# A change to a kernel

A Trainium2 kernel in raw Bass. Each change is traced through the code before it is run; then its result is given, and at the end why.

## The inputs

From the reference program:

~~~python
D_MODEL = 1024
BATCH = 1
SEQ = 512
DEPTH = 1
GRID_W = 64
CTX_LEN = 256
RET_HEADS = 4
RET_DK = D_MODEL // RET_HEADS
RET_DV = 2 * D_MODEL // RET_HEADS
RET_CHUNK = 128
DIFF_DH = 64
DIFF_HEADS = D_MODEL // (2 * DIFF_DH)
DIFF_DV = 2 * DIFF_DH
Q_BLOCK = 128
N_EXPERTS = 32
TOP_K = 4
D_FF = D_MODEL
SWIGLU_LIMIT = 7.0
SWIGLU_ALPHA = 1.702
MOE_BLOCK = 128
ROPE_BASE = 10000.0
EPS = 1e-6
RET_QK_W = RET_HEADS * RET_DK
RET_V_W = RET_HEADS * RET_DV
DIFF_QK_W = DIFF_HEADS * 2 * DIFF_DH
DIFF_V_W = DIFF_HEADS * DIFF_DV
IN_SPLITS = (RET_QK_W, RET_QK_W, RET_V_W, RET_V_W, DIFF_QK_W, DIFF_QK_W, DIFF_V_W, D_MODEL, D_MODEL)
IN_COLS = sum(IN_SPLITS)
kernel_name = "hybrid_retention_diffattn_moe_dit_block"
_drawn_inputs = setup_inputs
def setup_inputs(seed: int = 0) -> dict:
    key = jax.random.key(seed)
    ks = jax.random.split(key, 32)
    f32 = jnp.float32
    nrm = lambda k, shape, s: jax.random.normal(k, shape, f32) * s
    decay_base = jnp.asarray(np.log(2.0 ** (5 + np.arange(RET_HEADS)) - 1.0), f32)
    return {
        "x": nrm(ks[0], (BATCH, SEQ, D_MODEL), 1.0),
        "c": nrm(ks[1], (BATCH, D_MODEL), 1.0),
        "ctx": nrm(ks[2], (BATCH, CTX_LEN, D_MODEL), 1.0),
        "c_ctx": nrm(ks[3], (D_MODEL,), 1.0),
        "norm1_g": 1.0 + nrm(ks[4], (DEPTH, D_MODEL), 0.1),
        "norm2_g": 1.0 + nrm(ks[5], (DEPTH, D_MODEL), 0.1),
        "w_mod": nrm(ks[6], (DEPTH, D_MODEL, 6 * D_MODEL), 0.5 * D_MODEL ** -0.5),
        "b_mod": nrm(ks[7], (DEPTH, 6 * D_MODEL), 0.02),
        "w_in": nrm(ks[8], (DEPTH, D_MODEL, IN_COLS), D_MODEL ** -0.5),
        "ret_decay_logit": decay_base[None, None, :] + nrm(ks[9], (DEPTH, 2, RET_HEADS), 0.1),
        "ret_norm_g": 1.0 + nrm(ks[10], (DEPTH, RET_HEADS, RET_DV), 0.1),
        "diff_q_norm_g": 1.0 + nrm(ks[11], (DEPTH, DIFF_DH), 0.1),
        "diff_k_norm_g": 1.0 + nrm(ks[12], (DEPTH, DIFF_DH), 0.1),
        "diff_lambda": nrm(ks[13], (DEPTH, 4, DIFF_DH), 0.1),
        "diff_norm_g": 1.0 + nrm(ks[14], (DEPTH, DIFF_DV), 0.1),
        "w_br_ret": nrm(ks[15], (DEPTH, RET_V_W, D_MODEL), RET_V_W ** -0.5),
        "w_br_diff": nrm(ks[16], (DEPTH, DIFF_V_W, D_MODEL), DIFF_V_W ** -0.5),
        "w_out": nrm(ks[17], (DEPTH, D_MODEL, D_MODEL), D_MODEL ** -0.5),
        "router_w": nrm(ks[18], (DEPTH, D_MODEL, N_EXPERTS), D_MODEL ** -0.5),
        "router_b": nrm(ks[19], (DEPTH, N_EXPERTS), 0.01),
        "exp_w1": nrm(ks[20], (DEPTH, N_EXPERTS, D_MODEL, 2 * D_FF), D_MODEL ** -0.5),
        "exp_b1": nrm(ks[21], (DEPTH, N_EXPERTS, 2 * D_FF), 0.02),
        "exp_w2": nrm(ks[22], (DEPTH, N_EXPERTS, D_FF, D_MODEL), D_FF ** -0.5),
        "exp_b2": nrm(ks[23], (DEPTH, N_EXPERTS, D_MODEL), 0.02),
    }
def setup_inputs(seed=0):
    import zlib
    import numpy as np
    out = dict(_drawn_inputs(seed))
    spreads = {}
    factors = {'ret_norm_g': 3.147,
     'diff_q_norm_g': 5.822,
     'diff_k_norm_g': 6.012,
     'diff_lambda': 8.0,
     'diff_norm_g': 2.776,
     'router_b': 4.099,
     'exp_b1': 8.0,
     'exp_b2': 8.0}
    for name, (base, spread) in spreads.items():
        noise = np.random.default_rng([zlib.crc32(name.encode()), seed]).standard_normal(out[name].shape)
        drawn = base * np.exp(spread * noise) if base else spread * noise
        out[name] = __import__('jax').numpy.asarray(drawn.astype(out[name].dtype))
    for name, factor in factors.items():
        out[name] = (out[name] * factor).astype(out[name].dtype)
    return out
~~~

## The kernel

This version passes the check below. Parts that the changes do not touch are left out, as marked.

~~~python
from contextlib import ExitStack
import concourse.bass as bass
from concourse import mybir
F32 = mybir.dt.float32
F32R = mybir.dt.float32r
BF16 = mybir.dt.bfloat16
I32 = mybir.dt.int32
U32 = mybir.dt.uint32
ALU = mybir.AluOpType
ACT = mybir.ActivationFunctionType
AX = mybir.AxisListType
P = 128
D = 1024
KC = D // P
L = 512
LT = L // P
C = 256
CT = C // P
T = L + C
TT = T // P
COL = 512
KH = 4
# ... lines 23 to 27 left out
DK = D // RET_HEADS
# ... lines 29 to 31 left out
DH = 64
HG = 4
# ... lines 34 to 37 left out
ALPHA = 1.702
# ... lines 39 to 52 left out
C_ID = 0
# ... lines 54 to 58 left out
C_IOTA = C_ROPE_D + LT * 2 * DH
# ... lines 60 to 70 left out
A_PROB = 0
A_AT = 3072
A_OY, A_DV, A_DQT, A_DKT = 4608, 5632, 8704, 10752
# ... lines 74 to 79 left out
A_BSRC, A_BR = 1024, 0
A_GAP = 13312
A_RT = 15872
A_EW = 10240
A_XG, A_Y, A_GS, A_TH, A_AC = 0, 1024, 2048, 3072, 9216
MOD_A = 2 * D // COL
MOD_BEFORE = {3: (4, 5, 6), 4: (7,), 5: (8,), 6: (9,), 7: (10,)}
def mod_bank(c):
    return c if c < MOD_A else 6 + c % 2
# ... lines 89 to 94 stand in the diff
    return j if isinstance(i, int) and i == 0 else i * MOE_N - (MOE_N - FIRST) + j
def rounds(i, j):
    return j // ERAW if isinstance(i, int) and i == 0 else i * (MOE_N // ERAW) + (j - (MOE_N - FIRST)) // ERAW
def gb_bank(n):
    return (6, 7, 2, 3, 4, 5)[n % 6]
def raw_slot(i, j):
    return j % ERAW if isinstance(i, int) and i == 0 else (j - (MOE_N - FIRST)) % ERAW
class Steps:
    def __init__(self, eng, sem, base=0):
        self.eng, self.sem, self.base, self.k = eng, sem, base, 0
    def did(self, ins):
        ins.then_inc(self.sem, 1)
        self.k += 1
    def wait(self):
        self.eng.wait_ge(self.sem, self.base + self.k)
def build(nc, a, scratch):
    mod_d, h2_d, list_d, acc_d, accr_d = scratch
    ctx = ExitStack()
    with ctx:
        def sb(name, shape, dt=F32):
            return ctx.enter_context(nc.sbuf_tensor(name, shape, dt))
        def sem(name):
            return ctx.enter_context(nc.semaphore(name))
        cst = sb("cst", [P, N_CONST])
        raw = sb("raw", [P, NRAW, KH, COL])
        whi = sb("whi", [P, NSPL, KH, COL], F32R)
        wlo = sb("wlo", [P, NSPL, KH, COL], F32R)
        hhi = sb("hhi", [P, KC, T], F32R)
        hlo = sb("hlo", [P, KC, T], F32R)
        yhi = sb("yhi", [P, KH, L], F32R)
        ylo = sb("ylo", [P, KH, L], F32R)
        ar = sb("ar", [P, A_WORDS])
        cc = sb("cc", [P, KC, 2])
        ct = sb("ct", [P, KC, 2])
        mcols = sb("mcols", [P, 5, KC])
        ones = sb("ones", [P, 16])
        ss = sb("ss", [P, 16])
        sm = sb("sm", [P, 16])
        rs = sb("rs", [P, 16])
        rs2 = sb("rs2", [P, 8])
        half = sb("half", [P, 16])
        hsc = sb("hsc", [P, RET_HEADS, 8])
        hs = sb("hs", [P, 8])
        gqk = sb("gqk", [P, 2, DH])
        dng = sb("dng", [P, 1])
        lam = sb("lam", [P, 8])
        nmx = sb("nmx", [P, 2, 2])
# ... lines 142 to 148 stand in the diff
            n = 1
            for s in shape:
                n *= s
            v = ar[:, off:off + n]
            if len(shape) == 1:
                return v
            names = "abc"[:len(shape)]
            return v.rearrange("p (%s) -> p %s" % (" ".join(names), " ".join(names)),
                               **{names[k]: shape[k] for k in range(len(shape) - 1)})
        ps = ctx.enter_context(nc.psum_tensor("ps", [P, 8, 512], F32))
        psf = ps[:, :, :].rearrange("p b n -> p (b n)")
        ident = cst[:, C_ID:C_ID + P]
# ... lines 161 to 229 left out
        p_done = sem("p_done")
        a_done = sem("a_done")
        at_turned = sem("at_turned")
        at_out = sem("at_out")
        ov_done = sem("ov_done")
        ob_out = sem("ob_out")
        ob_sum = sem("ob_sum")
        ob_rstd = sem("ob_rstd")
        yd_done = sem("yd_done")
        yd_turned = sem("yd_turned")
        yd_hi = sem("yd_hi")
        yd_lo = sem("yd_lo")
        bd_done = sem("bd_done")
# ... lines 243 to 348 left out
        def act_gate(act, hi, used, base, done, after=None):
            per = 0
            for cg in range(2):
# ... lines 352 to 354 left out
                for f in range(4):
# ... lines 356 to 358 left out
                    act.activation(F(A_TMP if base == GA0 else A_OY, 2, 512)[:, c % 2, :], ps[:, c, :],
                                   ACT.Tanh, scale=0.5).then_inc(gg_tanh, 1)
# ... lines 361 to 364 left out
        def bias_thirds(dve, tl, bias, c):
# ... lines 366 to 369 left out
            cols = slice(c * 1024, (c + 1) * 1024)
# ... lines 371 to 381 left out
        def dve_gate(dve, lo, base, done, summed=None, low=None):
# ... lines 383 to 385 left out
            for cg in range(2):
                lo(base, per, 0, 2 * cg + 1)
                lo(base, per, 0, 2 * cg + 2)
                for f in range(4):
# ... lines 390 to 396 left out
                    V.scalar_tensor_tensor(out=acc[:, c, :],
                                           in0=F(A_TMP if base == GA0 else A_OY, 2, 512)[:, c % 2, :], scalar=1.0,
                                           in1=acc[:, c, :], op0=ALU.add, op1=ALU.mult).then_inc(gg_out, 1)
# ... lines 400 to 406 left out
        def _(sp):
# ... lines 408 to 431 left out
            def ret_head(h, js):
                for j in js:
                    if j < 2:
                        load(w_in[:, bass.ds(h * DK + (RQ, RK)[j], DK)].rearrange("(k p) n -> p k n", p=P),
                             RET0, RET_N, h, j, cols=DK)
# ... lines 437 to 463 left out
            for off, src in ((A_GFB, mod_d[0:1, 5 * D:6 * D]), (A_GAB, mod_d[0:1, 2 * D:3 * D]),
                             (A_A2B, mod_d[0:1, 4 * D:5 * D]), (A_SH2B, mod_d[0:1, 3 * D:4 * D]),
                             (A_HT, a["norm2_g"])):
                sp.dma_start(F(off, D), src.broadcast_to((P, D))).then_inc(vec2, 16)
# ... lines 468 to 476 left out
            sp.dma_start(rb[:, :], a["router_b"].broadcast_to((P, N_EXPERTS))).then_inc(rw_loaded, 16)
# ... lines 478 to 533 left out
        def _(pool):
            st = Steps(pool, pool_pre)
            pool.dma_start(cst[:, :], a["consts"]).then_inc(s_const, 16)
            pool.dma_start(F(A_BMOD, 6 * D)[0:2, :], a["b_mod"].broadcast_to((2, 6 * D))).then_inc(s_bmod, 16)
            pool.dma_start(mcols[:, 4, :], a["norm1_g"].rearrange("o (k p) -> p (o k)", p=P),
                           allow_slow_non_contiguous=True).then_inc(s_small, 16)
            pool.dma_start(lgx[:, :], a["ret_decay_logit"].rearrange("o n -> o n").broadcast_to((P, 8))).then_inc(s_small, 16)
# ... lines 541 to 543 left out
            pool.dma_start(gqk[:, 0, :], a["diff_q_norm_g"].broadcast_to((P, DH))).then_inc(s_small, 16)
            pool.dma_start(gqk[:, 1, :], a["diff_k_norm_g"].broadcast_to((P, DH))).then_inc(s_small, 16)
            pool.dma_start(dng[:, :], a["diff_norm_g"].rearrange("o p -> p o"),
                           allow_slow_non_contiguous=True).then_inc(s_small, 16)
            pool.dma_start(lamt[:, :, :].rearrange("p a b -> p (a b)"),
                           a["diff_lambda"].broadcast_to((P, 4 * DH))).then_inc(s_small, 16)
# ... lines 550 to 571 left out
            rstd(ss[:, 0:TT], TT, D, st).then_inc(x_rstd, 1)
# ... lines 573 to 576 left out
            with pool.Fori(0, RET_HEADS) as h:
                pool.wait_ge(o_sq, at(h, LT, LT))
                rstd(ss[:, 0:LT], LT, DV, Steps(pool, pool_r, h)).then_inc(o_rstd, 1)
# ... lines 580 to 582 left out
            with pool.Fori(0, GROUPS) as g:
                for t in range(LT + TT):
# ... lines 585 to 590 left out
                    rstd(ss[:, 0:8], 8, DH, Steps(pool, pool_d, at(g, PD, t)), out=rs[:, 0:8] if t % 2 else rs2[:, 0:8]).then_inc(q_rstd, 1)
                for t in range(LT):
                    pool.wait_ge(ob_sum, at(g, LT, t + 1))
                    rstd(ss[:, 8:12], HG, 2 * DH, Steps(pool, pool_d, at(g, PD, LT + TT + t)),
                         out=rs[:, 8:12]).then_inc(ob_rstd, 1)
            pool.wait_ge(m_lo, KC)
            pool.memset(allone, 1.0).then_inc(ones_made, 1)
            for t in range(LT):
                pool.wait_ge(n2_sq, t + 1)
                rstd(ss[:, t:t + 1], 1, D, Steps(pool, pool_t, t), out=rs[:, t:t + 1], m0=t).then_inc(n2_rstd, 1)
# ... lines 601 to 616 left out
            pool.tensor_copy(sel[0:96, :], eye3[:, 0:1].broadcast_to((96, P))).then_inc(sel_ready, 1)
# ... lines 618 to 641 left out
            def scatter(i):
                pool.wait_ge(y_out, i * 2 + 2)
                hold()
                pool.indirect_dma_start(acc_d, bass.IndirectOffsetOnAxis(ap=cur[:, 0:1], axis=0),
                                        F(A_Y, D), None, compute_op=ALU.add).then_inc(y_added, 16)
# ... lines 647 to 669 left out
        def _(act):
            def hi(base, per, i, j):
# ... lines 672 to 675 left out
                act.activation(whi[:, j % NSPL, :, :], raw[:, s, :, :], ACT.Copy).then_inc(hi_made, 1)
# ... lines 677 to 681 left out
            act.activation(ct[:, :, :], cc[:, :, :], ACT.Tanh, scale=0.5).then_inc(c_tanh, 1)
# ... lines 683 to 685 left out
            for t in range(TT):
# ... lines 687 to 689 left out
                act.activation(F(A_SQ, D), F(A_X, TT, D)[:, t, :], ACT.Square,
                               accum_out=ss[:, t:t + 1]).then_inc(x_sq, 1)
# ... lines 692 to 698 left out
            for k in range(KC):
                act.wait_ge(h_turned, k + 1)
                act.activation(hhi[:, k, 0:L], ps[:, 2 * (k % 3), :], ACT.Identity,
                               bias=mcols[:, 0, k:k + 1], scale=mcols[:, 1, k:k + 1]).then_inc(h_hi, 1)
                act.activation(hhi[:, k, L:T], ps[:, 2 * (k % 3) + 1, 0:C], ACT.Identity,
                               bias=mcols[:, 2, k:k + 1], scale=mcols[:, 3, k:k + 1]).then_inc(h_hi, 1)
# ... lines 705 to 711 left out
            with act.Fori(0, RET_HEADS) as h:
# ... lines 713 to 715 left out
                act.activation(F(A_DEC, 1536)[:, WIN:WIN + 640], cst[:, C_WIN + 256:C_WIN + WIN], ACT.Exp,
                               scale=hs[:, 0:1], bias=hs[:, 2:3]).then_inc(r_exp, 1)
                act.activation(F(A_TMP, 1024)[:, 0:640], cst[:, C_WIN + 256:C_WIN + WIN], ACT.Exp,
                               scale=hs[:, 1:2], bias=hs[:, 3:4]).then_inc(r_exp, 1)
# ... lines 720 to 723 left out
                for f in range(4):
                    act.activation(rawqk[:, f, :], ps[:, f, :], ACT.Copy,
                                   scale=DK ** -0.5 if f < 2 else 1.0).then_inc(qk_out, 1)
                act.activation(F(A_KT, 2, T)[:, :, L:T], ps[:, 4, :].rearrange("p (c n) -> p c n", c=2),
                               ACT.Copy).then_inc(qk_out, 1)
# ... lines 729 to 731 left out
                for t in range(TT):
                    act.activation(F(A_V, TT, DV)[:, t, :], ps[:, (5 + t) % 8, :], ACT.Copy).then_inc(v_out, 1)
# ... lines 734 to 736 left out
                for t in range(LT):
                    act.activation(F(A_GATE, LT, DV)[:, t, :], ps[:, 3 + t, :], ACT.Tanh,
                                   scale=0.5).then_inc(g_tanh, 1)
                for t in range(LT):
# ... lines 741 to 743 left out
                    act.activation(F(A_TMP, L), ps[:, (5 + t) % 8, :], ACT.Square,
                                   accum_out=ss[:, t:t + 1]).then_inc(o_sq, 1)
                for c in range(4):
                    act.wait_ge(yt_done, at(h, LT, LT))
                    act.activation(yhi[:, c, :], ps[:, 1 + c, :], ACT.Identity,
                                   scale=hs[:, 4 + c:5 + c]).then_inc(yt_hi, 1)
# ... lines 750 to 754 left out
            with act.Fori(0, GROUPS) as g:
# ... lines 756 to 758 left out
                rawt = F(A_PROB, TT, 512)
                def tile_out(n, bank):
                    act.activation(rawt[:, n % TT, :], ps[:, bank, :], ACT.Copy).then_inc(q_raw, 1)
# ... lines 762 to 767 left out
                for t in range(TT):
                    n = LT + t
                    if n >= TT:
                        q = n - TT
                        act.wait_ge(q_turned, at(g, LT + TT, q + 1))
                        act.activation(F(A_DQT, HG, L)[:, :, q * P:(q + 1) * P],
                                       ps[:, 2 + q % 2, :].rearrange("p (c n) -> p c n", c=HG),
                                       ACT.Copy).then_inc(q_out, 1)
                    tile_out(n, (4 + t) % 8)
                def k_turned(t):
                    act.wait_ge(q_turned, at(g, LT + TT, LT + t + 1))
                    act.activation(F(A_DKT, HG, T)[:, :, t * P:(t + 1) * P],
                                   ps[:, 2 + t % 2, :].rearrange("p (c n) -> p c n", c=HG),
                                   ACT.Copy).then_inc(q_out, 1)
# ... lines 782 to 787 left out
                for t in range(TT):
                    act.activation(F(A_DV, TT, 512)[:, t, :], ps[:, (4 + t) % 8, :],
                                   ACT.Copy).then_inc(dv_out, 1)
                k_turned(TT - 1)
                hi(*B, 7)
                NU = LT * HG
                def softmax(u, s):
                    act.wait_ge(mx_done, at(g, NU, u + 1))
                    act.activation(F(A_PROB, 2, 2, T)[:, u % 2, s, :],
                                   psf[:, (u % 2) * 1536 + s * T:(u % 2) * 1536 + (s + 1) * T],
# ... lines 798 to 830 stand in the diff
            act.wait_ge(accr_stored, 16)
            act.dma_start(F(A_ACC2, 4096), accr_d).then_inc(accr_back, 16)
            def merged_high(c):
                act.wait_ge(m_sum, c + 1)
                if c == KH:
                    act.wait_ge(w_used, OUT0 - RET0)
                act.activation(mhi[c], F(A_ACC, KC, L)[:, c, :], ACT.Copy, scale=0.5).then_inc(m_hi, 1)
            act_gate(act, hi, used, GB0, 8, merged_high)
            for j in range(2, 4):
                hi(OUT0, 0, 0, j)
            for t in range(LT):
# ... lines 842 to 844 left out
                act.activation(F(A_ACC2, D), F(A_XN, LT, D)[:, t, :], ACT.Square,
                               accum_out=ss[:, t:t + 1]).then_inc(n2_sq, 1)
            act.wait_ge(n2_sq, LT)
            def gate_exp(t):
                act.wait_ge(g_arg, t + 1)
                act.activation(gate[:, t, :], topv[:, t, 4:8], ACT.Exp,
                               accum_out=gsum[:, t, 0:1]).then_inc(g_exp, 1)
            for t in range(LT):
                for q in range(2):
                    act.wait_ge(h2_turned, 2 * t + q + 1)
                    act.activation(F(A_H2T, KC, L)[:, 4 * q:4 * q + 4, t * P:(t + 1) * P],
                                   ps[:, q, :].rearrange("p (c n) -> p c n", c=4), ACT.Copy).then_inc(h2_out, 1)
# ... lines 857 to 859 left out
            def hi_e(i, j):
# ... lines 861 to 866 left out
                act.activation(e_whi[j % ESPL], e_raw[s], ACT.Copy).then_inc(e_hi, 1)
            xthi = yhi[:, 0:2, :].rearrange("p a (k n) -> p (a k) n", n=P)
            acthi = ylo[:, 0:2, :].rearrange("p a (k n) -> p (a k) n", n=P)
            def x_high(n):
                for q in range(2):
                    act.wait_ge(xt_turned, n * 2 + q + 1)
                    act.activation(xthi[:, 4 * q:4 * q + 4, :], ps[:, q, :].rearrange("p (c n) -> p c n", c=4),
                                   ACT.Copy).then_inc(xt_hi, 1)
            def tanh(i, hf):
                act.wait_ge(glu_min, i * 2 + hf + 1)
                act.activation(F(A_TH, 2, COL)[:, hf, :], F(A_GS, 2, COL)[:, hf, :], ACT.Tanh,
                               scale=0.5 * ALPHA).then_inc(glu_tanh, 1)
            def act_high(i):
                for hf in range(2):
                    act.wait_ge(act_turned, i * 2 + hf + 1)
                    act.activation(acthi[:, 4 * hf:4 * hf + 4, :], ps[:, hf, :].rearrange("p (c n) -> p c n", c=4),
                                   ACT.Copy, scale=0.5).then_inc(act_hi, 1)
            def give_y(i, last):
                act.wait_ge(cur_ready, i + 1)
                act.wait_ge(e_used, last + 1)
                for c in range(2):
                    act.activation(F(A_Y, D)[:, c * COL:(c + 1) * COL], ps[:, 6 + c, :], ACT.Copy,
                                   scale=cur[:, 1:2].bitcast(F32)).then_inc(y_out, 1)
# ... lines 890 to 903 left out
            act.activation(denseT, ps[0:N_EXPERTS, 1, :], ACT.Copy).then_inc(dense_out, 1)
            for t in range(LT):
                rows_out = F((A_Y, A_GS, A_TH, A_AC)[t], D)
                for c in range(2):
                    act.wait_ge(gb_done, 2 * LT if t == LT - 1 else 2 * t + c + 1)
                    act.activation(rows_out[:, c * COL:(c + 1) * COL], ps[:, gb_bank(2 * t + c), :],
                                   ACT.Copy).then_inc(gb_out, 1)
# ... lines 911 to 933 left out
        def _(dve):
# ... lines 935 to 958 left out
            V.tensor_reduce(lam[:, 0:2], lamt[:, 0:4:2, :], AX.X, ALU.add).then_inc(r_arg, 1)
# ... lines 960 to 995 left out
            def mod_row(c):
                dve.wait_ge(mod_used, 2 * c + 2)
                V.tensor_tensor(bm[0:2, c, :], ps[0:2, mod_bank(c), :], bm[0:2, c, :], ALU.add).then_inc(mod_rows, 1)
# ... lines 999 to 1007 left out
            V.scalar_tensor_tensor(out=mcols[:, 3, :], in0=mcols[:, 3, :], scalar=1.0, in1=mcols[:, 4, :],
                                   op0=ALU.add, op1=ALU.mult).then_inc(mod_vec, 1)
# ... lines 1010 to 1030 left out
            with dve.Fori(0, RET_HEADS) as h:
# ... lines 1032 to 1042 left out
                V.tensor_tensor(dec[:, 0:WIN], dec[:, 0:WIN], F(A_TMP, 1024)[:, 0:WIN], ALU.add).then_inc(r_head, 1)
# ... lines 1044 to 1053 left out
                for f in range(4):
# ... lines 1055 to 1057 left out
                    if f % 2 == 0:
                        cos = cst[:, c0:c0 + GRID_H].unsqueeze(2).broadcast_to((P, GRID_H, GRID_W))
                        sin = cst[:, c0 + GRID_H:c0 + 2 * GRID_H].unsqueeze(2).broadcast_to((P, GRID_H, GRID_W))
                    else:
                        b0 = c0 + 2 * GRID_H
                        cos = cst[:, b0:b0 + GRID_W].unsqueeze(1).broadcast_to((P, GRID_H, GRID_W))
                        sin = cst[:, b0 + GRID_W:b0 + 2 * GRID_W].unsqueeze(1).broadcast_to((P, GRID_H, GRID_W))
# ... lines 1065 to 1069 left out
                    dst = F(A_QT, 2, L)[:, f, :] if f < 2 else F(A_KT, 2, T)[:, f - 2, 0:L]
                    V.tensor_tensor(dst, tmp[:, 0, :], tmp[:, 1, :], ALU.add).then_inc(rope_done, 1)
# ... lines 1072 to 1075 left out
                for t in range(LT):
                    dve.wait_ge(g_tanh, at(h, LT, t + 1))
                    V.scalar_tensor_tensor(out=gt[:, t, :], in0=gt[:, t, :], scalar=1.0, in1=ps[:, 3 + t, :],
                                           op0=ALU.add, op1=ALU.mult).then_inc(g_out, 1)
# ... lines 1080 to 1088 left out
                for t in range(LT):
                    V.scalar_tensor_tensor(out=gt[:, t, :], in0=ps[:, (5 + t) % 8, :], scalar=rs[:, t:t + 1],
                                           in1=gt[:, t, :], op0=ALU.mult, op1=ALU.mult).then_inc(y_done, 1)
                for c in range(4):
                    dve.wait_ge(yt_hi, at(h, 4, c + 1))
                    V.scalar_tensor_tensor(out=ylo[:, c, :], in0=ps[:, 1 + c, :], scalar=hs[:, 4 + c:5 + c],
                                           in1=yhi[:, c, :].bitcast(F32), op0=ALU.mult,
                                           op1=ALU.subtract).then_inc(yt_lo, 1)
                for f in range(KC):
                    if f == 4:
                        lo(*B, 8)
                    branch_ready(*B, br_done, f)
                    V.tensor_tensor(acc[:, f, :], acc[:, f, :], ps[:, branch_bank(f), :], ALU.add).then_inc(br_out, 1)
                assert sr.k == RS, sr.k
            dve_gate(dve, lo, GA0, 0)
            sq = F(A_AT, 3, 512)
            with dve.Fori(0, GROUPS) as g:
# ... lines 1106 to 1112 stand in the diff
                lo(*B, 3)
                rawt = F(A_PROB, TT, 512)
                def norm_rope(n):
                    r = rawt[:, n % TT, :]
                    heads = lambda v: v.rearrange("p (g d) -> p g d", d=DH)
                    is_k, t = (0, n) if n < LT else (1, n - LT)
                    dve.wait_ge(q_raw, at(g, NQ, n + 1))
                    if n:
                        dve.wait_ge(q_ready, at(g, NQ, n))
                    dve.wait_ge(q_sq, at(g, NQ, n + 1))
                    V.tensor_reduce(ss[:, 0:8], heads(sq[:, 2, :]), AX.X, ALU.add).then_inc(q_sum, 1)
                    sd.did(V.tensor_tensor(heads(r), heads(r), gqk[:, is_k, :].unsqueeze(1).broadcast_to((P, 8, DH)),
                                           ALU.mult))
                    sd.wait()
                    if t < LT:
                        tab = cst[:, C_ROPE_D + t * 2 * DH:C_ROPE_D + (t + 1) * 2 * DH]
                        cos = tab[:, 0:DH].unsqueeze(1).broadcast_to((P, 8, DH))
                        V.tensor_tensor(heads(sq[:, 0, :]), heads(r), cos, ALU.mult)
                        halves = lambda v: v.rearrange("p (g s d) -> p g s d", s=2, d=16)
                        sin = tab[:, DH:2 * DH].rearrange("p (a s d) -> p a s d", s=2, d=16)
                        for hf in range(2):
                            for ax in range(2):
                                pick = lambda v, s: v.rearrange("p (g x s d) -> p g x s d", x=2, s=2, d=16)[:, :, ax, s, :]
                                sd.did(V.tensor_tensor(pick(sq[:, 1, :], hf), pick(r, 1 - hf),
                                                       sin[:, ax, hf, :].unsqueeze(1).broadcast_to((P, 8, 16)),
                                                       ALU.mult))
                        sd.wait()
                        sd.did(V.tensor_tensor(r, sq[:, 0, :], sq[:, 1, :], ALU.add))
                        sd.wait()
                    dve.wait_ge(q_rstd, at(g, NQ, n + 1))
                    V.tensor_tensor(heads(r), heads(r), (rs if n % 2 else rs2)[:, 0:8].unsqueeze(2).broadcast_to((P, 8, DH)),
# ... lines 1144 to 1154 left out
                def biggest(u):
                    dve.wait_ge(s_done, at(g, NU, u + 1))
                    s0 = (u % 2) * 1536
                    V.tensor_reduce(nmx[:, u % 2, :], psf[:, s0:s0 + 2 * T].rearrange("p (s n) -> p s n", s=2),
                                    AX.X, ALU.max, negate=True).then_inc(mx_done, 1)
                def combine(u):
                    pr = F(A_PROB, 2, 2, T)[:, u % 2]
                    r = rd[:, u // HG % 2, u % HG, :]
                    dve.wait_ge(p_done, at(g, 2 * NU, 2 * u + 2))
                    sd.did(V.reciprocal(r, den[:, u % 2, :]))
                    sd.wait()
                    sd.did(V.scalar_tensor_tensor(out=ratio[:, u % 2, :], in0=r[:, 1:2], scalar=den[:, u % 2, 0:1],
                                                  in1=lam[:, 5:6], op0=ALU.mult, op1=ALU.mult))
# ... lines 1168 to 1199 stand in the diff
                        lo(*B, 8)
                    branch_ready(*B, bd_done, f)
                    V.tensor_tensor(acc[:, f, :], acc[:, f, :], ps[:, branch_bank(f), :], ALU.add).then_inc(bd_out, 1)
                assert sd.k == DS, sd.k
            tl = Steps(dve, tail)
            acc2 = F(A_ACC2, KC, L)
            def merged(c):
                if c == 0:
                    dve.wait_ge(accr_back, 16)
                dve.wait_ge(gg_out, KC + c + 1)
                V.tensor_tensor(acc[:, c, :], acc[:, c, :], acc2[:, c, :], ALU.add).then_inc(m_sum, 1)
# ... lines 1211 to 1223 left out
            tl.did(V.scalar_tensor_tensor(out=F(A_A2B, D), in0=F(A_A2B, D), scalar=1.0, in1=F(A_HT, D),
                                          op0=ALU.add, op1=ALU.mult))
            def new_x(c, t):
# ... lines 1227 to 1232 left out
                tmpx = cst[:, (C_WIN, C_ROPE_D)[t % 2]:(C_WIN, C_ROPE_D)[t % 2] + COL]
                if 4 * c + t >= 2:
                    dve.wait_ge(xn_done, 4 * c + t - 1)
                tl.did(V.tensor_tensor(tmpx, ps[:, 4 * c + t, :], F(A_GAB, D)[:, c * COL:(c + 1) * COL], ALU.mult))
                tl.wait()
                V.tensor_tensor(xn[:, t, c * COL:(c + 1) * COL], xn[:, t, c * COL:(c + 1) * COL], tmpx,
                                ALU.add).then_inc(xn_done, 1)
            def norm2(t):
# ... lines 1241 to 1245 left out
                tl.did(V.scalar_tensor_tensor(out=ht, in0=xn[:, t, :], scalar=rs[:, t:t + 1], in1=F(A_A2B, D),
                                              op0=ALU.mult, op1=ALU.mult))
                tl.wait()
                V.tensor_tensor(ht, ht, F(A_SH2B, D), ALU.add).then_inc(n2_done, 1)
# ... lines 1250 to 1283 left out
            def place(t):
# ... lines 1285 to 1292 left out
                for n in range(n0, n1):
                    tl.wait()
                    tl.did(V.tensor_tensor_reduce(out=junk32[:, :], in0=onehot[:, n, :], in1=ps[:, 4 + t, 0:N_EXPERTS],
                                                  scale=1.0, scalar=0.0, op0=ALU.mult, op1=ALU.add,
                                                  accum_out=slot[:, n:n + 1]))
                tl.wait()
                V.scalar_tensor_tensor(out=lrow[:, n0:n1], in0=slot[:, n0:n1], scalar=float(N_EXPERTS),
                                       in1=topf[:, t, 0:TOP_K], op0=ALU.mult, op1=ALU.add).then_inc(route_ready, 1)
# ... lines 1301 to 1322 left out
            V.tensor_scalar(count_i[0:1, 0:1], ps[0:1, 0, 2 * (OVER + 2):2 * (OVER + 2) + 1], float(N_EXPERTS), None,
                            ALU.add).then_inc(items_ready, 1)
# ... lines 1325 to 1353 left out
            def activate(i, between):
                ms = lambda k: i * MS + k
                dve.wait_ge(e_used, chunk(i, FIRST - 1) + 1)
                for hf in range(2):
                    V.tensor_scalar(gs[:, hf, :], ps[:, 2 + hf, :], LIMIT, None, ALU.min).then_inc(glu_min, 1)
                between()
                for hf in range(2):
                    V.tensor_scalar(ac[:, hf, :], ps[:, 4 + hf, :], -LIMIT, LIMIT, ALU.max, ALU.min).then_inc(moe_step, 1)
                for hf in range(2):
                    dve.wait_ge(glu_tanh, i * 2 + hf + 1)
                    V.scalar_tensor_tensor(out=gs[:, hf, :], in0=th[:, hf, :], scalar=1.0, in1=gs[:, hf, :],
                                           op0=ALU.add, op1=ALU.mult).then_inc(moe_step, 1)
                for hf in range(2):
                    dve.wait_ge(moe_step, ms(3 + hf))
                    V.scalar_tensor_tensor(out=ac[:, hf, :], in0=ac[:, hf, :], scalar=1.0,
                                           in1=gs[:, hf, :], op0=ALU.add, op1=ALU.mult).then_inc(act_done, 1)
            def act_low(i):
                for hf in range(2):
                    dve.wait_ge(act_hi, i * 2 + hf + 1)
# ... lines 1373 to 1404 left out
            for t in range(LT):
# ... lines 1406 to 1409 left out
                V.tensor_tensor(xn[:, t, :], xn[:, t, :], s, ALU.add).then_inc(res_ready, 1)
        @block.tensor
        def _(pe):
            def mm(out, lhsT, rhs, start, stop, skip=False):
                return pe.matmul(out, lhsT, rhs, start=start, stop=stop, skip_group_check=skip)
# ... lines 1415 to 1443 left out
            def branch(base, per, i, done, ready):
                for jj in range(2):
                    j = 6 + jj
                    split_ready(base, per, i, j)
                    order = [(f, kq) for kq in range(KH) for f in range(4)] if jj == 0 else \
                        [(f, kq) for f in range(4) for kq in range(KH)]
                    for f, kq in order:
                        if jj == 0 and f == 0:
                            ready(kq)
                        wh = whi[:, j % NSPL, kq, f * P:(f + 1) * P]
                        wl = wlo[:, j % NSPL, kq, f * P:(f + 1) * P]
                        o = ps[:, branch_bank(4 * jj + f), :]
                        mm(o, wh, yhi[:, kq, :], kq == 0, False)
                        mm(o, wh, ylo[:, kq, :], False, False)
                        last = mm(o, wl, yhi[:, kq, :], False, kq == KH - 1)
                        if kq == KH - 1:
                            last.then_inc(done if f < 3 else w_used, 1)
# ... lines 1461 to 1504 left out
            with pe.Fori(0, RET_HEADS) as h:
# ... lines 1506 to 1555 left out
                for t in range(LT):
                    pe.wait_ge(y_done, at(h, LT, t + 1))
                    for c in range(4):
                        last = pe.transpose(ps[:, 1 + c, t * P:(t + 1) * P],
                                            F(A_GATE, LT, DV)[:, t, c * P:(c + 1) * P], ident)
# ... lines 1561 to 1563 left out
                branch(*B, br_done, row_ready)
                pe.wait_ge(br_out, at(h, KC, 8))
            gates(GA0, lambda c: None)
            with pe.Fori(0, GROUPS) as g:
                B = (DIFF0, DIFF_N, g)
                NQ, NU = LT + TT, LT * HG
# ... lines 1570 to 1576 left out
                def turn(n):
# ... lines 1578 to 1580 left out
                    for c in range(HG):
                        last = pe.transpose(ps[:, 2 + (n % 2), c * P:(c + 1) * P],
                                            F(A_PROB, TT, 512)[:, n % TT, c * P:(c + 1) * P], ident)
# ... lines 1584 to 1600 left out
                qT, kT = F(A_DQT, HG, L), F(A_DKT, HG, T)
                vv = F(A_DV, TT, 512)
                def scores(u):
                    qt, c = u // HG, u % HG
                    s0 = (u % 2) * 3
                    for s in range(2):
                        q = qT[s * DH:(s + 1) * DH, c, qt * P:(qt + 1) * P]
                        k = kT[s * DH:(s + 1) * DH, c, :]
                        cuts = ((512, 768), (0, 512)) if s == 0 else ((256, 768), (0, 256))
                        for n, (k0, k1) in enumerate(cuts):
                            col = s * T + k0
                            if s == 1 and n == 1:
                                pe.wait_ge(s_middle, at(g, NU, u + 1))
                            last = mm(psf[:, s0 * 512 + col:s0 * 512 + col + k1 - k0], q, k[:, k0:k1], True, True)
                            if s == 0 and n == 0:
                                last.then_inc(s_middle, 1)
# ... lines 1617 to 1659 stand in the diff
            def half_ready(c):
                pe.wait_ge(m_lo, KH if c == 0 else KC)
            proj_tokens(OUT0, 0, 0, 0, LT, lambda t: t, half=half_ready, xh=mhi, xl=mlo)
            proj_tokens(OUT0, 0, 0, 2, LT, lambda t: 4 + t, xh=mhi, xl=mlo, tile_done=xp_done)
            tri = cst[:, C_TRI:C_TRI + P]
            pe.wait_ge(pool_pre, 1)
            def places(t):
                pe.wait_ge(m_ready, t + 1)
                if t == 0:
                    pe.wait_ge(ones_made, 1)
                for s in range(t):
                    mm(ps[:, 4 + t, 0:N_EXPERTS], allone, mask3[:, s, 0:32], s == 0, False)
                mm(ps[:, 4 + t, 0:N_EXPERTS], tri, mask3[:, t, 0:32], t == 0, True).then_inc(pos_done, 1)
            pe.wait_ge(rw_loaded, 32)
            for t in range(LT):
# ... lines 1675 to 1677 left out
                for q in range(2):
                    if t:
                        pe.wait_ge(h2_out, 2 * (t - 1) + q + 1)
                    for c in range(4):
                        k = 4 * q + c
                        last = pe.transpose(ps[:, q, c * P:(c + 1) * P],
                                            F(A_HT, 2, D)[:, t % 2, k * P:(k + 1) * P], ident)
# ... lines 1685 to 1688 left out
                for k in range(KC):
                    last = mm(ps[:, 2 + t % 2, 0:N_EXPERTS], F(A_H2T, KC, L)[:, k, t * P:(t + 1) * P], rw[:, k, :],
# ... lines 1691 to 1695 left out
            for t in range(LT):
                last = mm(ps[0:96, 0, 0:1], mask3[:, t, :], ones[:, 0:1], t == 0, t == LT - 1)
            last.then_inc(cnt_done, 1)
            pe.wait_ge(flag_ready, 1)
            mm(ps[0:96, 0, 0:1], tri[0:96, 0:96], small[0:96, 0:1], True, True).then_inc(opos_done, 1)
            pe.wait_ge(oh_ready, 1)
            oh = small[0:96, 8:8 + OVER + 2]
            mm(ps[0:1, 0, 0:OVER + 2], cst[0:96, C_CODE:C_CODE + 1], oh, True, True)
            mm(ps[0:1, 0, OVER + 2:2 * OVER + 4], cst[0:96, C_EXP:C_EXP + 1], oh, True, True)
            mm(ps[0:1, 0, 2 * OVER + 4:2 * OVER + 5], small[0:96, 0:1], ones[0:96, 0:1], True, True).then_inc(items_done, 1)
            xthi = yhi[:, 0:2, :].rearrange("p a (k n) -> p (a k) n", n=P)
            xtlo = yhi[:, 2:4, :].rearrange("p a (k n) -> p (a k) n", n=P)
            acthi = ylo[:, 0:2, :].rearrange("p a (k n) -> p (a k) n", n=P)
            actlo = ylo[:, 2:4, :].rearrange("p a (k n) -> p (a k) n", n=P)
            bias = F(A_BIAS, 1024).bitcast(BF16)
            def turn_x():
                for q in range(2):
                    for c in range(4):
                        k = 4 * q + c
                        last = pe.transpose(ps[:, q, c * P:(c + 1) * P], F(A_XG, D)[:, k * P:(k + 1) * P], ident)
# ... lines 1716 to 1724 left out
            def up(i):
                pe.wait_ge(sel_ready, i + 1)
                for kk in range(KC):
                    pe.wait_ge(e_lo, chunk(i, kk) + 1)
                    for b in range(4):
                        o = ps[:, 2 + b, :]
                        cols = slice(b * COL, (b + 1) * COL)
# ... lines 1732 to 1740 left out
            def down(i, at_i, j0):
                pe.wait_ge(act_lo, i * 2 + 2)
                pe.wait_ge(y_out, i * 2 + 2)
                for k in range(MOE_N - FIRST):
                    j = j0 + k
                    pe.wait_ge(e_lo, chunk(at_i, j) + 1)
                    for q in range(2):
                        kk = 2 * k + q
                        for c in range(2):
                            o = ps[:, 6 + c, :]
                            cols = slice(q * D + c * COL, q * D + (c + 1) * COL)
# ... lines 1752 to 1855 left out
~~~

## The check

Each version is built for the chip and then run in the instruction-level simulator with its race detector on. The run must end, and the outputs must be finite and agree with the reference within bounds. A version can fail by a data race, a semaphore race, a deadlock, NaN or inf, wrong values, a read of memory that it has not written, or a refusal by the build. The simulator fills memory that was never written with NaN and refuses most reads of bytes that still belong to an earlier tile.

## Change 1, to the kernel above

~~~diff
--- before.py
+++ after.py
@@ -89,6 +89,9 @@
 def branch_bank(c):
     return (5 + c) % 8
 TURN_K = (1, 2, 3, 4, 5)
+TURN0 = 6 * COL
+HEAD0 = TURN0 + T
+TURN_CUTS = ((COL, T), (0, COL))
 def at(i, per, k):
     return i * per + k
 def chunk(i, j):
@@ -142,7 +145,6 @@
         den = sb("den", [P, 2, 2])
         rd = sb("rd", [P, 2, HG, 2])
         ratio = sb("ratio", [P, 2, 1])
-        yscale = sb("yscale", [P, HG])
         sel = sb("sel", [P, P], BF16)
         small = sb("small", [P, 32])
         def F(off, *shape):
@@ -798,33 +800,33 @@
                                    ACT.Exp, bias=nmx[:, u % 2, s:s + 1],
                                    accum_out=den[:, u % 2, s:s + 1]).then_inc(p_done, 1)
                 def turned_out(u):
-                    act.wait_ge(at_turned, at(g, NU, u + 1))
-                    act.activation(F(A_AT, 2, T)[:, u % 2, :], psf[:, (u % 2) * 1536:(u % 2) * 1536 + T],
-                                   ACT.Copy).then_inc(at_out, 1)
-                def out_squares(qt):
-                    act.wait_ge(ov_done, at(g, NU, HG * qt + HG))
-                    for c in range(HG):
-                        ins = act.activation(F(A_OY, 2, 512)[:, 0, c * P:(c + 1) * P], ps[:, 6 + qt % 2, c * P:(c + 1) * P],
-                                             ACT.Square, scale=rd[:, qt % 2, c, 0:1], accum_out=ss[:, 8 + c:9 + c])
-                    ins.then_inc(ob_sum, 1)
-                def y_high(qt):
-                    act.wait_ge(yd_turned, at(g, LT, qt + 1))
-                    act.activation(yhi[:, :, qt * P:(qt + 1) * P],
-                                   ps[:, 6 + qt % 2, :].rearrange("p (c n) -> p c n", c=HG),
-                                   ACT.Identity, scale=dng[:, 0:1]).then_inc(yd_hi, 1)
-                softmax(0, 0)
-                softmax(0, 1)
+                    for hf, (k0, k1) in enumerate(TURN_CUTS):
+                        act.wait_ge(at_turned, at(g, 2 * NU, 2 * u + hf + 1))
+                        act.activation(F(A_AT, 2, T)[:, u % 2, k0:k1], psf[:, TURN0 + k0:TURN0 + k1],
+                                       ACT.Copy).then_inc(at_out, 1)
+                def head_out(u):
+                    qt, c = u // HG, u % HG
+                    act.wait_ge(ov_done, at(g, NU, u + 1))
+                    act.activation(F(A_DQT, HG, L)[:, c, qt * P:(qt + 1) * P],
+                                   psf[:, HEAD0:HEAD0 + P], ACT.Copy,
+                                   scale=rd[:, qt % 2, c, 0:1]).then_inc(ob_out, 1)
+                def y_high(c):
+                    act.wait_ge(yd_turned, at(g, HG, c + 1))
+                    act.activation(yhi[:, c, :], ps[:, 1 + c, :], ACT.Identity, scale=dng[:, 0:1]).then_inc(yd_hi, 1)
+                for u in range(2):
+                    softmax(u, 0)
+                    softmax(u, 1)
                 for u in range(NU):
                     turned_out(u)
-                    if u + 1 < NU:
-                        softmax(u + 1, 0)
-                        softmax(u + 1, 1)
-                    if u % HG == 0 and u:
-                        out_squares(u // HG - 1)
-                    if u % HG == 3 and u > HG:
-                        y_high(u // HG - 1)
-                out_squares(LT - 1)
-                y_high(LT - 1)
+                    if u + 2 < NU:
+                        softmax(u + 2, 0)
+                    if u:
+                        head_out(u - 1)
+                    if u + 2 < NU:
+                        softmax(u + 2, 1)
+                head_out(NU - 1)
+                for c in range(HG):
+                    y_high(c)
                 hi(*B, 8)
                 hi(*B, 9)
             act.wait_ge(bd_out, KC * GROUPS)
@@ -1106,7 +1108,7 @@
                 B = (DIFF0, DIFF_N, g)
                 NQ = LT + TT
                 NU = LT * HG
-                DS = 8 * 6 + 2 * 1 + 2 * NU + LT
+                DS = 8 * 6 + 2 * 1 + 2 * NU
                 sd = Steps(dve, d_step, g * DS)
                 lo(*B, 1)
                 lo(*B, 2)
@@ -1168,32 +1170,42 @@
                     sd.wait()
                     V.scalar_tensor_tensor(out=pr[:, 0, :], in0=pr[:, 1, :], scalar=ratio[:, u % 2, :], in1=pr[:, 0, :],
                                            op0=ALU.mult, op1=ALU.add).then_inc(a_done, 1)
+                oy = F(A_DQT, HG, L)
+                def squares(u):
+                    qt, c = u // HG, u % HG
+                    o = oy[:, c, qt * P:(qt + 1) * P]
+                    dve.wait_ge(ob_out, at(g, NU, u + 1))
+                    ins = V.tensor_tensor_reduce(out=F(A_OY, HG, P)[:, c, :], in0=o, in1=o, scale=1.0, scalar=0.0,
+                                                 op0=ALU.mult, op1=ALU.add, accum_out=ss[:, 8 + c:9 + c])
+                    if c == HG - 1:
+                        ins.then_inc(ob_sum, 1)
                 def out_tile(qt):
-                    heads = lambda v: v.rearrange("p (g d) -> p g d", d=2 * DH)
                     dve.wait_ge(ob_rstd, at(g, LT, qt + 1))
-                    if qt:
-                        dve.wait_ge(yd_turned, at(g, LT, qt))
-                    sd.did(V.tensor_tensor(yscale[:, :], rs[:, 8:12], rd[:, qt % 2, :, 0:1].rearrange("p g o -> p (g o)"),
-                                           ALU.mult))
-                    sd.wait()
-                    V.tensor_tensor(heads(F(A_OY, 2, 512)[:, 1, :]), heads(ps[:, 6 + qt % 2, :]),
-                                    yscale[:, :].unsqueeze(2).broadcast_to((P, HG, 2 * DH)), ALU.mult).then_inc(yd_done, 1)
-                def y_low(qt):
-                    dve.wait_ge(yd_hi, at(g, LT, qt + 1))
-                    cols = lambda v: v[:, :, qt * P:(qt + 1) * P]
-                    V.scalar_tensor_tensor(out=cols(ylo), in0=ps[:, 6 + qt % 2, :].rearrange("p (c n) -> p c n", c=HG),
-                                           scalar=dng[:, 0:1], in1=cols(yhi).bitcast(F32), op0=ALU.mult,
+                    o = oy[:, :, qt * P:(qt + 1) * P]
+                    V.tensor_tensor(o, o, rs[:, 8:12].unsqueeze(2).broadcast_to((P, HG, 2 * DH)),
+                                    ALU.mult).then_inc(yd_done, 1)
+                def y_low(c):
+                    dve.wait_ge(yd_hi, at(g, HG, c + 1))
+                    V.scalar_tensor_tensor(out=ylo[:, c, :], in0=ps[:, 1 + c, :], scalar=dng[:, 0:1],
+                                           in1=yhi[:, c, :].bitcast(F32), op0=ALU.mult,
                                            op1=ALU.subtract).then_inc(yd_lo, 1)
+                biggest(0)
+                biggest(1)
+                combine(0)
                 for u in range(NU):
-                    biggest(u)
-                    combine(u)
+                    if u + 2 < NU:
+                        biggest(u + 2)
+                    if u + 1 < NU:
+                        combine(u + 1)
                     if u % HG == 2 and u > HG:
                         out_tile(u // HG - 1)
-                    if u % HG == 0 and u > HG:
-                        y_low(u // HG - 2)
-                y_low(LT - 2)
+                    if u >= 2:
+                        squares(u - 2)
+                for u in range(NU - 2, NU):
+                    squares(u)
                 out_tile(LT - 1)
-                y_low(LT - 1)
+                for c in range(HG):
+                    y_low(c)
                 dve.wait_ge(acc_zeroed, 1)
                 for f in range(KC):
                     if f == 4:
@@ -1617,43 +1629,53 @@
                     last.then_inc(s_done, 1)
                 def turn_probs(u):
                     pe.wait_ge(a_done, at(g, NU, u + 1))
-                    s0 = (u % 2) * 1536
+                    if u >= 2:
+                        pe.wait_ge(ob_out, at(g, NU, u - 1))
+                    for hf, (k0, k1) in enumerate(TURN_CUTS):
+                        if hf and u:
+                            pe.wait_ge(at_out, at(g, 2 * NU, 2 * u))
+                        for m in range(k0 // P, k1 // P):
+                            last = pe.transpose(psf[:, TURN0 + m * P:TURN0 + (m + 1) * P],
+                                                F(A_PROB, 2, 2, T)[:, u % 2, 0, m * P:(m + 1) * P], ident)
+                        last.then_inc(at_turned, 1)
+                def values(u):
+                    c = u % HG
+                    pe.wait_ge(at_out, at(g, 2 * NU, min(2 * u + 3, 2 * NU)))
+                    if u == NU - 1:
+                        pe.wait_ge(ob_out, at(g, NU, u))
                     for m in range(TT):
-                        last = pe.transpose(psf[:, s0 + m * P:s0 + (m + 1) * P],
-                                            F(A_PROB, 2, 2, T)[:, u % 2, 0, m * P:(m + 1) * P], ident)
-                    last.then_inc(at_turned, 1)
-                def values(u):
-                    qt, c = u // HG, u % HG
-                    pe.wait_ge(at_out, at(g, NU, u + 1))
-                    for m in range(TT):
-                        last = mm(ps[:, 6 + qt % 2, c * P:(c + 1) * P], F(A_AT, 2, T)[:, u % 2, m * P:(m + 1) * P],
+                        last = mm(psf[:, HEAD0:HEAD0 + P],
+                                  F(A_AT, 2, T)[:, u % 2, m * P:(m + 1) * P],
                                   vv[:, m, c * P:(c + 1) * P], m == 0, m == TT - 1)
                     last.then_inc(ov_done, 1)
                 def turn_y(qt):
                     pe.wait_ge(yd_done, at(g, LT, qt + 1))
                     for c in range(HG):
-                        last = pe.transpose(ps[:, 6 + qt % 2, c * P:(c + 1) * P],
-                                            F(A_OY, 2, 512)[:, 1, c * P:(c + 1) * P], ident)
-                    last.then_inc(yd_turned, 1)
+                        last = pe.transpose(ps[:, 1 + c, qt * P:(qt + 1) * P],
+                                            F(A_DQT, HG, L)[:, c, qt * P:(qt + 1) * P], ident)
+                        if qt == LT - 1:
+                            last.then_inc(yd_turned, 1)
                 pe.wait_ge(q_out, at(g, NQ, NQ))
                 pe.wait_ge(dv_out, at(g, TT, TT))
                 scores(0)
                 scores(1)
                 for u in range(NU):
+                    if u + 2 < NU:
+                        pe.wait_ge(p_done, at(g, 2 * NU, 2 * u + 2))
+                        scores(u + 2)
+                    if u == NU - 1:
+                        pe.wait_ge(p_done, at(g, 2 * NU, 2 * NU))
+                        turn_y(0)
+                        turn_y(1)
                     turn_probs(u)
-                    if u >= 1:
-                        if (u - 1) % HG == 0 and u - 1 >= 2 * HG:
-                            pe.wait_ge(yd_lo, at(g, LT, (u - 1) // HG - 1))
+                    if u:
                         values(u - 1)
-                    if u % HG == 3 and u > HG:
-                        turn_y(u // HG - 1)
-                    if u + 2 < NU:
-                        pe.wait_ge(at_out, at(g, NU, u + 1))
-                        scores(u + 2)
+                turn_y(2)
                 values(NU - 1)
-                turn_y(LT - 1)
-                pe.wait_ge(yd_lo, at(g, LT, LT))
-                branch(*B, bd_done, lambda c: None)
+                turn_y(3)
+                def head_ready(c):
+                    pe.wait_ge(yd_lo, at(g, HG, c + 1))
+                branch(*B, bd_done, head_ready)
                 pe.wait_ge(bd_out, at(g, KC, 8))
             gates(GB0, lambda c: None)
             pe.wait_ge(gg_out, 12)
~~~

### Trace

**Step 1, hunks.**
- H1: adds `TURN0 = 6*COL = 3072`, `HEAD0 = 3072+768 = 3840` and `TURN_CUTS = ((512,768),(0,512))`. In PSUM words, bank 6 is 3072..3583 and bank 7 is 3584..4095.
- H2: drops `yscale`.
- H3 (ScalarE): `turned_out` runs in two halves from banks 7 then 6. `head_out` goes from bank 7 to `A_DQT`, incrementing `ob_out`. `y_high` is per head from banks 1..4. The softmax lead is two.
- H4: `DS` loses `LT`.
- H5 (VectorE): `squares`, in-place `out_tile`, `y_low` per head, `biggest` two ahead, `combine` one ahead.
- H6 (TensorE): `turn_probs` uses banks 7 and 6, `values` uses bank 7, `turn_y` uses banks 1..4, plus new waits and `head_ready`.

**Step 2, names, sizes, counts.** `yscale` was used only in the old `out_tile`, which is gone. `ob_out` is declared in the kernel. `DS` is 48+2+32; `combine` calls `sd.did` twice, 32 over 16 units, and `out_tile` and `squares` call none, so dropping `LT` matches. `at_turned` and `at_out` give 32 per group and are waited with `2 * NU`. `yd_turned`, `yd_hi` and `yd_lo` give 4 per group with stride `HG` = 4. HEAD0 covers 3840..3967, inside bank 7, and no transfer crosses a bank.

**Step 3, score banks.** `scores(u+2)` overwrites banks 0-2 or 3-5 after `p_done >= 2u+2`, so both softmaxes of u have read them, and they waited for `mx_done`, so `biggest(u)` has read them too. `nmx[u%2]` is rewritten by `biggest(u+2)` after `s_done >= u+3`, which rests on the same `p_done`. This closes for u = 0, 7 and 13.

**Step 4, `A_PROB`, `den`, `A_AT`.** `softmax(u+2, .)` overwrites `A_PROB` slot u%2 after `turned_out(u)`, whose second half waits `at_turned >= 2u+2`, so the transposes have read it. `combine(u)` preceded them through `a_done`, so `den` is free as well. `turned_out(u)` writes `A_AT[u%2]`, last read by `values(u-2)`. That precedes `turn_probs(u)` on TensorE, whose matmuls complete in program order per the Trainium skill's TensorE page, and `at_turned` carries it. These close.

**Step 5, bank 7 between heads and transposes.** Can `values(u-1)` write HEAD0 while ScalarE reads the 512..768 half of turn u? It waits `at_out >= 2(u-1)+3 = 2u+1`, which is the first half of turn u: 3 for u=1, 17 for u=8. The last, `values(15)`, waits 32 and `ob_out >= 15`. Can `turn_probs(u)` write bank 7 while `head_out(u-2)` reads it? `ob_out >= u-1` covers that for u >= 2. Both close.

**Step 6, bank 7 between successive turns.** Does anything make ScalarE finish reading turn u-1 before half 0 of `turn_probs(u)` rewrites bank 7? The only direct wait is `if hf and u: pe.wait_ge(at_out, ... 2 * u)`, and `hf` is 0 for the bank-7 cut, so half 0 skips it.
- Middle trip, u=8: TensorE earlier passed `values(6)`, which waited `at_out >= 15`, covering turns 0..6 and the first half of turn 7. Half 0 of turn 8 is ordered.
- u=2: `values(0)` waited `at_out >= 3`, covering the first half of turn 1. Ordered.
- u=1: iteration 0 ran `scores(2)` and `turn_probs(0)`; `if u: values(u-1)` ran nothing. Iteration 1 waits `p_done >= 4`, runs `scores(3)`, and enters `turn_probs(1)`, which waits `a_done >= 2`. The `if u >= 2` wait is skipped. Then four... rather two transposes (m = 4, 5) write words 3584..3839 in bank 7.

Can those waits imply `turned_out(0)`? ScalarE's order is softmax(0), softmax(1), then `turned_out(0)`. `p_done` = 4 is reached by softmax(1,1), before `turned_out(0)`. `a_done` = 2 comes from `combine(1)`, which needs `p_done >= 4` and sits behind `biggest(2)`, which needs `s_done >= 3` from `scores(2)`. That was issued after `p_done >= 2` only. The waits inside `scores` are TensorE's own `s_middle`. No chain passes through `at_out`.

So the read `psf[:, TURN0 + 512:TURN0 + 768]` by ScalarE for turn 0 and the TensorE write of the same words for turn 1 are unordered. The `at_out >= 2` wait comes only after that write. The same gap recurs each group g. In likely timing the read finishes during `scores(3)`, so values may well be right, but that is speed, not order. The PSUM page warns that a TensorE write and a ScalarE read of one bank and quadrant collide.

**Step 7, bank 6 and the tail.** Half 1 of `turn_probs(u)` waits `at_out >= 2u`, so bank 6 is free. `turn_y(0)` and `turn_y(1)` write banks 1..4 at u=15 after `p_done >= 32`, when all softmax reads are over. `yd_turned` counts only on qt = 3, one per bank, so `y_high(c)` reads bank 1+c while TensorE is on later banks. `y_low(c)` follows `yd_hi`. `branch` opens on banks 5, 6, 7 and 0. Bank 7's last reader, `head_out(15)`, is behind `yd_done` 4, through `squares(15)` and `ob_sum`. Banks 1..4 come in jj = 1, after `yd_lo` 4. These close.

**Step 8, `A_DQT`, `ss`, `rs`.** `head_out(u)` overwrites head c's query columns after `ov_done`; `scores(u)` read them much earlier on TensorE. `squares(4)` writes `ss[:,8]` and the junk in `A_OY` only after `out_tile(0)` at u=6 waited `ob_rstd`, so GpSimd has read `ss`. The next rstd writes `rs[:,8:12]` after `squares(7)`, behind `out_tile(0)` on VectorE.

**Step 9, deadlock.** `turn_probs(u)` needs `head_out(u-2)`, in ScalarE iteration u-1, which needs `values(u-2)` in TensorE iteration u-1, which needs half 0 of `turned_out(u-1)`. The softmax before that head needs `scores(u+1)`, also TensorE iteration u-1. Each dependence points back; no cycle appears. `ACT.Copy` with a `[P,1]` scale also stands in `give_y`.

**Step 10, weighing.** The one fault is step 6: at u=1 bank 7 is rewritten without an order against ScalarE's read of turn 0. It exists on every schedule as a missing order, and a race detector should report it before any value is compared. The forecast is a data race; the remaining chance of a pass is that the detector judges by overlap in time, which may not occur.

Verdict before the run: it fails with a data race (chance of passing: 13 in 100).

### Result

The version failed with a data race.

~~~text
PsumBankConflict: PSUM bank conflict (core 0): PE WRITE(ps) and the earlier Activation READ(ps) both use PSUM bank 7, partitions 0-31, and nothing orders them: the earlier instruction is Activation instruction #221 and engine PE is only synchronized with Activation instructions through #220.
Prior Instruction I-1602 : ACT Activation wait:S[at_turned]>=R[Activation_tmp_1599] out=[dt.float32@ar_set+3584:[[17920, 128], [1, 256]]] in=[dt.float32@ps_set+3584:[[4096, 128], [1, 256]], 0, 1, 0] func=ActivationFunctionType.Copy  update:S[at_out]++1
Current Instruction I-5648 :  PE Matmult wait:S[a_done]>=R[PE_tmp_5614] out=[dt.float32@ps_set+3584:[[4096, 128], [1, 128]]] in=[dt.float32@cst_set:[[1879, 128], [1, 128]], dt.float32@ar_set+2048:[[17920, 128], [1, 128]]] start_tensor_calc=True stop_tensor_calc=True is_transpose=True tile_size=(128, 128) tile_position=(0, 0) 
~~~

## Trying a fix

Step 6 found this: Activation #221 (I-1602, bank 7, words 3584 on) is the first half of `turned_out(0)`. I-5648 reads `ar` at 2048 = 1536 + 512, so u=1, m=4. Half 0 needs `at_out >= 2u-1`; half 1 keeps `2u`.

~~~diff
--- before.py
+++ after.py
@@ -1633,6 +1633,6 @@
                         pe.wait_ge(ob_out, at(g, NU, u - 1))
                     for hf, (k0, k1) in enumerate(TURN_CUTS):
-                        if hf and u:
-                            pe.wait_ge(at_out, at(g, 2 * NU, 2 * u))
+                        if u:
+                            pe.wait_ge(at_out, at(g, 2 * NU, 2 * u - 1 + hf))
                         for m in range(k0 // P, k1 // P):
                             last = pe.transpose(psf[:, TURN0 + m * P:TURN0 + (m + 1) * P],
~~~

At u=1 half 0 now waits for `at_out` 1, the bank 7 copy of turn 0. That copy needs only half 0 of turn 0 and softmaxes of units 0 and 1, all fed by earlier TensorE work, so no cycle arises. For u >= 2, `values(u-2)` already waited for the same count. No counter total changes. The remaining risk is a second conflict that the first report hid, perhaps against a left-out line. Chance of passing: 85 in 100.

The patched version passed the check.

The run confirms that the patched version passes the whole check; it was not run on a chip. The patch cures the fault: `2 * u - 1 + hf` asks for exactly the copy that read the same bank in the turn before. It gives up only the overlap that was the fault. From u = 2 the first-cut wait repeats an order already held. No other printed place needs the mend.

## Why change 1 failed

The deciding rule is the Trainium skill's PSUM page: a TensorE write and a ScalarE read in one bank and quadrant at once raise `PSUM_COLLISION`, and the reader mostly gets wrong data. A chip is exposed too (not run).

Before the change, successive turns used alternate banks, and the `at_out` wait at `u + 1` ahead of `scores(u + 2)` stood before the next turn into the same banks.

The trace in hindsight. Step 6 decided the case. Its counts hold on a recount: `values(6)` waits 15, `values(0)` waits 3, and `p_done` reaches 4 before the first copy. The failing run settles that the checker judges by ordering, which removes step 10's doubt about overlap in time. Step 6's remark that values "may well be right" stays untested.

To carry over. When a PSUM bank or another buffer loses its double buffering and is reused each trip, trace the second trip separately: a wait behind a guard such as `if u >= 2`, or one supplied by a later-starting loop stage, can be absent there. The guard `if hf and u` skips the first cut on every trip, so an order from elsewhere must cover that cut on each trip.
